# A change to a kernel

A Trainium2 kernel in raw Bass. Each change is traced through the code before it is run; then its result is given, and at the end why.

## The inputs

From the reference program:

~~~python
D_MODEL = 1024
BATCH = 1
SEQ = 512
DEPTH = 1
DEC_BATCH = 8
DEC_SEQ = 1
PAST_LEN = 1024
PAGE_SIZE = 128
HEAD_DIM = 64
POOL_WINDOWS = (2, 4, 8, 16)
POOL_WIDTH = D_MODEL // 4
POOL_GROUP = POOL_WIDTH // len(POOL_WINDOWS)
POOL_STATE = max(POOL_WINDOWS) - 1
NSA_WIDTH = D_MODEL // 2
NSA_HEADS = NSA_WIDTH // HEAD_DIM
NSA_KV_HEADS = 2
NSA_REP = NSA_HEADS // NSA_KV_HEADS
N_BRANCH = 3
CMP_BLOCK = 32
CMP_STRIDE = 16
CMP_HIDDEN = 2 * HEAD_DIM
SEL_BLOCK = 64
SEL_TOPK = 16
CMP_PER_SEL = SEL_BLOCK // CMP_STRIDE
WINDOW = 512
FORCE_BONUS = 1000.0
MEM_LEN = 256
MEM_WIDTH = D_MODEL - POOL_WIDTH - NSA_WIDTH
MEM_HEADS = 4
MEM_HEAD_DIM = MEM_WIDTH // MEM_HEADS
ROPE_DIM = HEAD_DIM // 4
ROPE_THETA = 500000.0
N_EXPERT_GROUPS = 4
EXPERTS_PER_GROUP = 8
TOP_K_INNER = 2
EXPERT_FF = 512
Q_BLOCK = 128
N_KV_SLOTS = 4
NSA_KV_WIDTH = N_BRANCH * 2 * NSA_KV_HEADS * HEAD_DIM
GATE_WIDTH = NSA_HEADS * N_BRANCH
EPS = 1e-6
~~~

The reference program's inputs, by name, type and shape:

~~~text
x_prompt: float32 [1, 512, 1024]
x_sample: float32 [8, 1, 1024]
cache_kv: float32 [1, 80, 128, 4, 2, 64]
cache_win: float32 [1, 8, 512, 2, 2, 64]
state_pool: float32 [1, 8, 15, 256]
cache_mem_kv: float32 [1, 8, 256, 2, 4, 64]
page_table: int32 [8, 8]
mem_prompt: float32 [1, 256, 1024]
g_attn: float32 [1, 1024]
w_in: float32 [1, 1024, 1816]
g_q: float32 [1, 64]
g_k: float32 [1, 3, 64]
pe_cmp: float32 [1, 2, 32, 64]
w_cmp1: float32 [1, 2, 2048, 128]
w_cmp2: float32 [1, 2, 128, 64]
w_pool: float32 [1, 4, 64, 64]
s_pool: float32 [1, 256]
g_mem: float32 [1, 1024]
w_mem_kv: float32 [1, 1024, 512]
g_mq: float32 [1, 64]
g_mk: float32 [1, 64]
g_mix: float32 [1, 1024]
w_out: float32 [1, 1024, 1024]
g_ffn: float32 [1, 1024]
w_router1: float32 [1, 1024, 4]
b_router1: float32 [1, 4]
w_router2: float32 [1, 1024, 4, 8]
b_router2: float32 [1, 4, 8]
w_gate: float32 [1, 4, 8, 1024, 512]
w_up: float32 [1, 4, 8, 1024, 512]
w_down: float32 [1, 4, 8, 512, 1024]
~~~

## The kernel

This version passes the check below. Parts that the changes do not touch are left out, as marked.

~~~python
from contextlib import ExitStack
import concourse.bass as bass
from concourse import mybir
F32 = mybir.dt.float32
BF16 = mybir.dt.bfloat16
I32 = mybir.dt.int32
U32 = mybir.dt.uint32
ALU = mybir.AluOpType
ACT = mybir.ActivationFunctionType
AX = mybir.AxisListType
P = 128
D = 1024
KD = D // P
T = 512
NB = 8
PAST = 1024
PAGE = 128
HD = 64
R, G = 4, 2
H = R * G
MEM = 256
MH = 4
EPS = 1e-6
SCALE = HD ** -0.5
# ... lines 25 to 27 left out
TILES = T // P
ROWS = [P] * TILES + [NB]
# ... lines 30 to 35 stand in the diff
U0, Q0, K0, M0, V0, G0 = 0, 256, 768, 1152, 1408, 1792
# ... lines 37 to 42 stand in the diff
CAP = 64
NTOK = T + NB
# ... lines 45 to 95 left out
        before = ((tout + P - tin < win) & (tout + P - tin > 0)) / np.float32(win)
# ... lines 97 to 130 left out
class Kernel:
    def __init__(self, nc, ins, outs):
        self.nc, self.ins, self.outs = nc, ins, outs
        self.stack = ExitStack()
        self.n_sems, self.stage_sems = 0, []
    def sb(self, name, shape, dt=F32, stack=None):
        return (stack or self.stack).enter_context(self.nc.sbuf_tensor(name, shape, dt))
    def sem(self, name, stack):
        self.n_sems += 1
        s = self.nc.alloc_semaphore(f"{name}_{self.n_sems}")
        if stack is not self.stack:
            self.stage_sems.append(s)
        return s
    def close(self, stage):
        stage.close()
        self.nc.clear_and_free_semaphores(self.stage_sems)
        self.nc.all_engine_barrier()
# ... lines 148 to 153 stand in the diff
        first, sample = 2, 2 + TILES
# ... lines 155 to 171 stand in the diff
        x_in = [S(f"x_in{j}") for j in range(3)]
        dve_step = S("dve_step")
        xn_ready, xT_in_psum, xT_ready, z_in_psum, z_ready = (S(n) for n in (
            "xn_ready", "xT_in_psum", "xT_ready", "z_in_psum", "z_ready"))
        ms_ready, rms_ready, sq_ready, gms_ready, grms_ready, z_done, stored = (S(n) for n in (
# ... lines 177 to 182 stand in the diff
            return memz[:, t, :] if t < first else z[:, t - first, :]
# ... lines 184 to 197 stand in the diff
            sp.dma_start(w_mem[:, :, :], I["w_mem"].rearrange("(p k) n -> p k n", k=KD)).then_inc(wmem_in, 16)
            sp.dma_start(xin[1][0:rows[1], :], xs[1]).then_inc(x_in[1], 16)
            for j in range(4):
                sp.dma_start(early[:, 2 * j:2 * j + 2, :] if j < 3 else late[:, :, :], I["w_in"].rearrange("(p k) n -> p k n", k=KD)[:, 2 * j:2 * j + 2, :]).then_inc(win_in, 16)
                if j == 0:
                    sp.dma_start(g_head[:, :], I["g_head"].partition_broadcast(P)).then_inc(head_in, 16)
                    sp.dma_start(xin[2][0:rows[2], :], xs[2]).then_inc(x_in[2], 16)
            for t in range(3, n_items):
                sp.wait_ge(xn_ready, t - 2)
# ... lines 207 to 222 left out
            for t in range(5):
                r = ROWS[t]
                sp.wait_ge(z_done, first + t + 1)
                if t < TILES:
                    kv, win, at = O["kv_p"], O["win_p"], t * P
                else:
                    kv, win, at = O["kv_s"], None, 0
                dst = kv[at:at + r, :].rearrange("p (b s c) -> p b s c", b=2, s=2)
                sp.dma_start(dst[:, :, 0, :], k3(t, r)[:, 0:2, :]).then_inc(stored, 16)
                sp.dma_start(dst[:, :, 1, :], v3(t, r)[:, 0:2, :]).then_inc(stored, 16)
                if t < TILES:
                    sp.dma_start(win[at:at + r, 0:128], k3(t, r)[:, 2, :]).then_inc(stored, 16)
                    sp.dma_start(win[at:at + r, 128:256], v3(t, r)[:, 2, :]).then_inc(stored, 16)
                else:
                    dst = O["win_s"].rearrange("(b n) c -> b n c", b=NB)[:, T - 1, :]
                    sp.dma_start(dst[:, 0:128], k3(t, r)[:, 2, :]).then_inc(stored, 16)
                    sp.dma_start(dst[:, 128:256], v3(t, r)[:, 2, :]).then_inc(stored, 16)
# ... lines 240 to 248 stand in the diff
            w = (T - 1) * 256
            pool.dma_start(dst[:, 0:w].rearrange("b (a n) -> b a n", a=7), src[:, 256:256 + w].rearrange("b (a n) -> b a n", a=7)).then_inc(self.moved, 16)
# ... lines 251 to 258 stand in the diff
                dve.wait_ge(x_in[t % 3], 16 * (t // 3 + 1))
                if t >= 2:
                    dve.wait_ge(xT_in_psum, t - 1)
                ch.then(nc.vector.tensor_tensor_reduce(xn[0:r, t % 2, :], xin[t % 3][0:r, :], xin[t % 3][0:r, :], 1.0, 0.0,
                                                       ALU.mult, ALU.add, stat[0:r, t, 0:1]))
                nc.vector.tensor_scalar(stat[0:r, t, 1:2], stat[0:r, t, 0:1], 1.0 / D, EPS, ALU.mult, ALU.add).then_inc(ms_ready, 1)
# ... lines 265 to 270 left out
            def heads(t):
                r = rows[t]
                at, n = groups(t)
# ... lines 274 to 300 left out
                nc.vector.tensor_tensor(x2, rot[:, 2, :, :], rot[:, 3, :, :], ALU.add).then_inc(z_done, 1)
            norm(0)
            norm(1)
            for t in range(n_items):
# ... lines 305 to 312 stand in the diff
            def roots(t):
                n = groups(t)[1]
                act.wait_ge(gms_ready, t + 1)
                nc.scalar.activation(gstat[0:rows[t], t, 0:n], gstat[0:rows[t], t, 0:n], ACT.Sqrt).then_inc(grms_ready, 1)
            def take_x(t):
                act.wait_ge(xT_in_psum, t + 1)
                if t >= 2:
                    act.wait_ge(z_in_psum, done(t - 1))
                nc.scalar.copy(xT[:, t % 2, :, 0:rows[t]], pt[:, :, 0:rows[t]]).then_inc(xT_ready, 1)
# ... lines 322 to 324 left out
            for t in range(n_items):
# ... lines 326 to 330 left out
                for a in range(chunks[t]):
                    act.wait_ge(z_in_psum, done(t) + a + 1)
                    dst = memz[:, t, :] if t < first else z[0:r, t - first, a * ZC:(a + 1) * ZC]
                    nc.scalar.copy(dst, in_psum(t, a)).then_inc(z_ready, 1)
                act.wait_ge(z_ready, done(t + 1))
                at, n = groups(t)
                if t >= 2:
# ... lines 338 to 345 stand in the diff
                if t >= 1:
                    pe.wait_ge(xT_ready, t)
                for k in range(KD):
                    ins = nc.tensor.transpose(pt[:, k, 0:r], xn[0:r, t % 2, k:D:KD], self.c(C_ID, r, r))
                ins.then_inc(xT_in_psum, 1)
            def bank_free(t, a):
                if t == first and a < 2:
                    pe.wait_ge(z_ready, a + 1)
                if t > first:
                    pe.wait_ge(z_ready, done(t - 1) + a + 1)
# ... lines 356 to 363 left out
            for t in range(n_items):
# ... lines 365 to 377 left out
                else:
                    for a in range(chunks[t]):
# ... lines 380 to 386 stand in the diff
        if s == NB:
            for c in range(2):
                sp.dma_start(dst[:, c, :, 0:256], self.outs["kv_p"][256 * c:256 * c + 256, 0:256].rearrange("(p t) c -> p t c", t=2)).then_inc(self.kv_in[i % 4], 16)
            return
        src = self.ins["cache_kv"].rearrange("(g p t) c -> g p (t c)", p=64, t=2)
        for pg in range(4):
            at = sp.value_load(self.pages[0:1, bass.ds(s * NB + 4 * hf + pg, 1)], min_val=0, max_val=src.shape[0] - 1)
            half = slice(64 * (pg % 2), 64 * (pg % 2) + 64)
            sp.dma_start(dst[half, pg // 2, :, :].rearrange("p t c -> p (t c)"),
                         src[bass.ds(at, 1), :, :].rearrange("g p c -> (g p) c")).then_inc(self.kv_in[i % 4], 16)
    def half_in(self, eng, i):
        eng.wait_ge(self.kv_in[i % 4], sum(32 if HALVES[j][0] == NB else 64 for j in range(i % 4, i + 1, 4)))
    def stream(self):
        nc, I, O = self.nc, self.ins, self.outs
        st = ExitStack()
# ... lines 402 to 427 stand in the diff
        small_in_psum, q_ready, turned, out_a, out_d, sorted_ = (S(n) for n in (
            "small_in_psum", "q_ready", "turned", "out_a", "out_d", "sorted"))
        hid_in_psum, hx_ready, he_ready, gel_ready, kc_in_psum, vc_in_psum, kc_ready, vc_ready = (S(n) for n in (
            "hid_in_psum", "hx_ready", "he_ready", "gel_ready", "kc_in_psum", "vc_in_psum", "kc_ready", "vc_ready"))
        gate_out, gate_in, gclamp, gexp, gsig = (S(n) for n in ("gate_out", "gate_in", "gclamp", "gexp", "gsig"))
        scored, cs_in_psum, ec, pc, imp_in_psum, es, ps_ready, pT_in_psum, pT_ready, o_in_psum, oT_ready, os_in_psum = (S(n) for n in (
            "scored", "cs_in_psum", "ec", "pc", "imp_in_psum", "es", "ps_ready", "pT_in_psum", "pT_ready", "o_in_psum", "oT_ready", "os_in_psum"))
        ps, z = self.ps, self.z
# ... lines 436 to 442 left out
        slot_of = {s: j % 3 for j, s in enumerate(ORDER)}
# ... lines 444 to 451 left out
        late = self.w_a[:, 2048:6144]
        Vm = [self.w_a[:, at:at + 2048].rearrange("p (b j d) -> p b j d", b=4, j=2) for at in (6144, 0)]
        ssb, swb, smb = late[0:64, 0:1040], late[0:64, 1040:1568], late[0:32, 2400:2656]
        pTw = late[:, 1568:1824].rearrange("p (a b) -> p a b", a=4)
        pTm = late[:, 1824:1888].rearrange("p (a b) -> p a b", a=2)
        pTs = late[:, 1888:2400].rearrange("p (a b) -> p a b", a=8)
        dgn = late[0:64, 2656:2784].rearrange("p (a b) -> p a b", a=2)
        nw = late[0:NB, 2784:2912].rearrange("p (a b) -> p a b", a=2)
# ... lines 460 to 479 stand in the diff
                        src = ps[:, 5, :]
                    nc.vector.tensor_copy(dst, src).then_inc(out_d, 1)
            def gelu(j, q):
                dve.wait_ge(hid_in_psum, 2 * j + q + 1)
# ... lines 484 to 490 stand in the diff
                nc.vector.tensor_tensor(t, t, x, ALU.mult).then_inc(hx_ready, 1)
                dve.wait_ge(he_ready, 2 * j + q + 1)
                nc.vector.scalar_tensor_tensor(x, t, 1.0, x, ALU.add, ALU.mult).then_inc(gel_ready, 1)
            def keep_k(j):
                dve.wait_ge(kc_in_psum, j + 1)
                nc.vector.tensor_copy(kcT[:, 3 * j:3 * j + 3, 0:NC_S], ps[:, 6, 0:3 * NC_S].rearrange("p (s n) -> p s n", s=3)).then_inc(kc_ready, 1)
# ... lines 497 to 508 stand in the diff
                nc.vector.tensor_copy(Q[half, :].rearrange("p (b x) -> p b x", x=72)[:, :, g:g + 2 * R:2],
                                      cmp_[half, 0:32].rearrange("p (r b) -> p b r", r=R))
                for hp in range(2):
                    h = 2 * hp + g
# ... lines 513 to 519 stand in the diff
            def peak(j, rows, src, mark):
                ch.then(nc.vector.tensor_reduce(sst[0:rows, j, 0:1], src, AX.X, ALU.max))
                ch.then(nc.vector.tensor_scalar(sst[0:rows, j, 1:2], sst[0:rows, j, 0:1], -SCALE, None, ALU.mult))
                marks[mark] = ch.n
            def weights(j, rows, probs, gate, mark):
                ch.then(nc.vector.reciprocal(sst[0:rows, j, 3:4], sst[0:rows, j, 2:3]))
# ... lines 526 to 590 left out
            nc.vector.tensor_copy(late[:, 1888:2400], ps[:, 4, :])
# ... lines 592 to 594 left out
            nc.vector.tensor_copy(om, ps[:, 0, :]).then_inc(oT_ready, 1)
# ... lines 596 to 606 stand in the diff
            for b in range(NB):
                sp.dma_start(Vw[:, b, :, :], srcw[b, :, :, 128:256]).then_inc(v_in, 16)
            for u in range(2):
# ... lines 610 to 619 stand in the diff
            nc.gpsimd.memset(imp[:, :, :], 0.0).then_inc(zeroed, 1)
            def sort(i):
                s, hf = HALVES[i]
                self.half_in(pool, i)
# ... lines 624 to 641 stand in the diff
            for i in range(3, 6):
                sort(i)
            pool.wait_ge(gate_out, 16)
            with nc.allow_non_contiguous_dma("192 gates"):
                for b in range(NB):
                    pool.dma_start(g64[H * b:H * b + H, :], self.gate_dram[b].rearrange("(q c) -> c q", q=3)).then_inc(gate_in, 16)
            for i in range(6, len(HALVES)):
# ... lines 649 to 656 stand in the diff
                act.dma_start(winK[:, b % 2, :, :], srcw[b, :, :, 0:128]).then_inc(wk_in[b % 2], 16)
# ... lines 658 to 670 stand in the diff
                    nc.scalar.copy(dst, src).then_inc(out_a, 1)
                if s + 2 < NB:
                    act.wait_ge(turned, first[s] + 8)
                    load(s + 2)
# ... lines 675 to 681 stand in the diff
                tanh(j, 0)
# ... lines 683 to 688 left out
            nc.scalar.activation(smb[:, :], smb[:, :], ACT.Exp, bias=sst[0:32, 1, 1:2], scale=SCALE,
                                 accum_out=sst[0:32, 1, 2:3]).then_inc(es, 1)
            act.wait_ge(steps_d, marks["wmax"])
            nc.scalar.activation(swb[:, 1:513], swb[:, 1:513], ACT.Exp, bias=sst[:, 2, 1:2], scale=SCALE,
                                 accum_out=sst[:, 2, 2:3]).then_inc(es, 1)
            tanh(2, 1)
            act.wait_ge(steps_d, marks["cmax"])
            nc.scalar.activation(scb[:, 0:NC_S], scb[:, 0:NC_S], ACT.Exp, bias=sst[:, 0, 1:2], scale=SCALE,
                                 accum_out=sst[:, 0, 2:3]).then_inc(es, 1)
# ... lines 698 to 709 stand in the diff
                    pe.wait_ge(out_d if n % 2 else out_a, n // 2)
                dst = ps[:, 4 + n % 2, :]
# ... lines 712 to 730 left out
            def small():
                for r in range(R):
                    nc.tensor.transpose(cmp_[:, 8 * r:8 * r + 8], z[0:NB, smp, Q0 + 128 * r:Q0 + 128 * r + 128], ident(NB))
                for j in range(2):
                    nc.tensor.transpose(cmp_[:, 32 + 8 * j:40 + 8 * j], z[0:NB, smp, M0 + 128 * j:M0 + 128 * j + 128], ident(NB))
                for j in range(2):
                    ins = nc.tensor.transpose(cmp_[:, 48 + 8 * j:56 + 8 * j], z[0:NB, smp, K0 + 128 * (j + 1):K0 + 128 * (j + 2)], ident(NB))
                ins.then_inc(small_in_psum, 1)
            def compress(j, q, taps):
                if taps[0] == 0:
                    last = ORDER[3 * j + 2]
                    upto = first[last] + min(4, units[last])
                    pe.wait_ge(out_a, upto // 2)
# ... lines 744 to 756 stand in the diff
            def score(s, part):
                q = Q[:, 64 * s:64 * s + 64]
# ... lines 759 to 767 left out
                elif part == 2:
                    for a in range(2):
                        nc.tensor.matmul(misc[64:96, 128:384], Qm[:, a, 32 * s:32 * s + 32], KmT[:, a, :], **add)
                else:
                    for a in range(2):
                        ins = nc.tensor.matmul(misc[0:64, 64 + a:65 + a], q, kTn[:, a, s:s + 1], **add)
# ... lines 774 to 789 stand in the diff
                    turn(s, u)
                    if before is not None:
                        score(before, u)
                if s == NB:
                    score(before, 2)
# ... lines 795 to 800 stand in the diff
                if j in (4, 7):
# ... lines 802 to 827 left out
            at = lambda b, n: slice(32 * (b % 4), 32 * (b % 4) + n)
# ... lines 829 to 857 left out
            for n, (src, bank, wide) in enumerate(((oa, 4, 128), (om, 5, 256))):
                for c in range(H if n == 0 else MH):
                    for u in range(2):
# ... lines 861 to 866 stand in the diff
        w, RG = self.w_b, 2 * D + 256 + 36
# ... lines 868 to 875 left out
        I, consts_in, wout_in, x_in = self.ins, self.mix_consts_in, self.wout_in, self.x4_in
# ... lines 877 to 886 left out
    def attend(self):
        nc, I, O = self.nc, self.ins, self.outs
        st = ExitStack()
        S = lambda n: self.sem(n, st)
        ps, z, o = self.ps, self.z, self.o
# ... lines 892 to 900 left out
        zb = self.sb("zb2", [1, 512], BF16, stack=st)
        mz_in, gclamp, gexp, steps, zeroed, turned, out_a, out_d = (S(n) for n in (
# ... lines 903 to 919 left out
        block = st.enter_context(nc.Block("attend"))
        @block.sync
        def _(sp):
            for j in range(2):
                sp.dma_start(mz[:, j, :], O["mem_p"][j * P:(j + 1) * P, :]).then_inc(mz_in, 16)
            self.load_mix(sp)
        @block.gpsimd
        def _(pool):
            nc.gpsimd.memset(zb[:, :], 0.0).then_inc(zeroed, 1)
        @block.tensor
        def _(pe):
# ... lines 931 to 982 left out
            def value(u):
# ... lines 984 to 992 left out
                for j in range(2):
# ... lines 994 to 1003 left out
                    else:
                        v = V0 + 128 * (1 if kind == "sel" else 2) + 64 * j
                        for i, r in enumerate(rs):
                            c = 2 * r + j
                            for k in range(t + 1):
                                at = 128 * ((t + 1) * i + k)
# ... lines 1010 to 1030 left out
        def _(dve):
# ... lines 1032 to 1109 left out
        def _(act):
# ... lines 1111 to 1115 left out
            def exp(u):
# ... lines 1117 to 1125 left out
                else:
                    n = shape(u)[0]
                    for i in range(2 * n):
                        ins = nc.scalar.activation(pr[:, i // n, i % n, :], sc[:, i // n, i % n, :], ACT.Exp, bias=stt[:, u % 2, 1, i:i + 1],
                                                   scale=SCALE, accum_out=stt[:, u % 2, 2, i:i + 1])
# ... lines 1131 to 1149 left out
    def mix(self):
        nc, I, O = self.nc, self.ins, self.outs
        st = ExitStack()
        S = lambda n: self.sem(n, st)
        ps, z, o = self.ps, self.z, self.o
# ... lines 1155 to 1163 left out
        junk = self.sb("junk4", [P, 512], stack=st)
# ... lines 1165 to 1175 left out
        stored = [S(f"h_stored{j}") for j in range(2)]
# ... lines 1177 to 1185 left out
        block = st.enter_context(nc.Block("mix"))
        @block.sync
        def _(sp):
            for u in range(3):
                self.load_unit(sp, u)
            sp.wait_ge(u_kept, 2)
            for u in range(6, 8):
                self.load_unit(sp, u)
            for t in range(NT):
                r = ROWS[t]
                if t == NT - 1:
                    sp.wait_ge(h_in_psum, TILES + 4)
                    for u in range(3, 5):
                        self.load_unit(sp, u)
                sp.wait_ge(hn_ready, t + 1)
                sp.dma_start(self.hn_dram[t * P:t * P + r, :], hn[0:r, t % 2, :]).then_inc(stored[t % 2], 16)
                sp.dma_start(O["y"][t * P:t * P + r, :], h[0:r, t % 2, :]).then_inc(stored[t % 2], 16)
                if t + 2 < NT:
                    sp.wait_ge(stored[t % 2], 32 * (t // 2 + 1))
                    sp.dma_start(xin[0:ROWS[t + 2], t % 2, :], I["x"][(t + 2) * P:(t + 2) * P + ROWS[t + 2], :]).then_inc(x_in[t % 2], 16)
            sp.wait_ge(stored[0], 32 * ((NT + 1) // 2))
            sp.wait_ge(stored[1], 32 * (NT // 2))
            sp.wait_ge(l_out, NT)
            self.load_unit(sp, 5)
        @block.gpsimd
        def _(pool):
            nc.gpsimd.tensor_copy(zu[:, 0:TILES, :], z[:, 0:TILES, U0:U0 + 256]).then_inc(u_kept, 1)
            nc.gpsimd.tensor_copy(zu[0:NB, TILES, :], z[0:NB, TILES, U0:U0 + 256]).then_inc(u_kept, 1)
            nc.gpsimd.memset(one[:, :, :, :], 0.0).then_inc(cleared, 1)
            nc.gpsimd.memset(cnt[:, :, :], 0.0).then_inc(cleared, 1)
            nc.gpsimd.memset(lg[:, :, :], 0.0).then_inc(cleared, 1)
            pool.wait_ge(table_ready, 1)
            pool.wait_ge(stored[0], 32 * ((NT + 1) // 2))
            pool.wait_ge(stored[1], 32 * (NT // 2))
            pool.wait_ge(l_in_psum, NT)
            for p in range(2):
                self.gather(pool, p)
        @block.tensor
        def _(pe):
# ... lines 1225 to 1332 left out
        def _(act):
# ... lines 1334 to 1366 left out
        def _(dve):
# ... lines 1368 to 1387 left out
            def norm_mix(t):
# ... lines 1389 to 1394 left out
                parts = ((zu[0:r, t, :], 0, 256), (ot[0:r, 0:512], 256, 512), (ot[0:r, 512:768], 768, 256))
# ... lines 1396 to 1554 left out
    def experts(self):
        nc, I, O = self.nc, self.ins, self.outs
        st = ExitStack()
        S = lambda n: self.sem(n, st)
        ps, xg, xg_in, unit_in = self.ps, self.xg, self.xg_in, self.unit_in
# ... lines 1560 to 1562 left out
        xT = self.sb("xTe", [P, 2, KD, 2 * CAP], stack=st)
# ... lines 1564 to 1582 left out
        block = st.enter_context(nc.Block("experts"))
        @block.sync
        def _(sp):
            for u in range(8, NU):
                if u >= RING:
                    n, m = (u - RING) // 3, (u - RING) % 3
                    if m == 0:
                        sp.wait_ge(gate_done, 2 * n + 2)
                    elif m == 1:
                        sp.wait_ge(up_done, 2 * n + 2)
                    else:
                        sp.wait_ge(y_in_psum, 2 * n + 2)
                self.load_unit(sp, u)
            with needed(sp):
                sp.wait_ge(y_in_psum, 2 * NEXP)
                vg, vu = (I[w].rearrange("(e p k) f -> e p k f", p=P, k=KD) for w in ("w_gate", "w_up"))
                vd = I["w_down"].rearrange("(e h p j) d -> e p h j d", h=2, p=P, j=KF // 2)
                with sp.Fori(0, NOVER) as j:
                    sp.wait_ge(tile_free, j + 1)
                    e = sp.value_load(self.over_e[0:1, bass.ds(j, 1)], min_val=0, max_val=NEXP - 1)
                    for u, v in enumerate((vg, vu)):
                        sp.dma_start(self.gate_or_up(u), v[bass.ds(e, 1), :, :, :].rearrange("e p k f -> (e p) k f")).then_inc(o_w_in, 16)
                    sp.dma_start(self.down_half(2), vd[bass.ds(e, 1), :, :, :, :].rearrange("e p h j d -> (e p) h j d")).then_inc(o_w_in, 16)
        @block.gpsimd
        def _(pool):
            pool.wait_ge(x_turned, 2)
            self.gather(pool, 2)
            for n in range(NEXP):
                if n % 2 == 0 and n // 2 + 3 < NEXP // 2:
                    pool.wait_ge(x_turned, n + 4)
                    self.gather(pool, n // 2 + 3)
                pool.wait_ge(y_copied, n + 1)
                if n >= 1:
                    pool.wait_ge(y_out, 16 * n)
                scatter(pool, n, n % 2, y_out)
            pool.wait_ge(self.moved, 32)
            pool.wait_ge(y_out, 16 * NEXP)
            with needed(pool):
                pool.wait_ge(x_turned, NEXP)
                pool.wait_ge(y_copied, NEXP)
                pool.sem_inc(tile_free, 1)
                for j in range(NOVER):
                    n = NEXP + j
                    pool.indirect_dma_start(out=xg[0:CAP, 0, :], out_offset=None, in_=self.hn_dram,
                                            in_offset=bass.IndirectOffsetOnAxis(ap=self.over_rows[:, j:j + 1].bitcast(U32), axis=0),
                                            bounds_check=NTOK - 1, oob_is_err=False).then_inc(o_xg_in, 16)
                    pool.wait_ge(o_y_ready, j + 1)
                    scatter(pool, n, 0, o_y_out)
                    pool.wait_ge(o_y_out, 16 * (j + 1))
                    pool.sem_inc(tile_free, 1)
        @block.tensor
        def _(pe):
            def turn(out, rows, chunks):
                m, w = rows.shape
                ident = self.consts[0:m, C_ID:C_ID + m]
                for k in range(chunks):
                    dst, src = ps[:, out, m * k:m * k + m], rows[:, k:w:chunks]
# ... lines 1640 to 1717 left out
        def _(dve):
# ... lines 1719 to 1752 left out
        def _(act):
            def tanh(n):
                act.wait_ge(gate_done, n * 2 + 2)
                if n >= 2:
                    act.wait_ge(hh_ready, n - 1)
                nc.scalar.activation(gc[:, n % 2, :], ps[0:2 * CAP, n % 2, 0:FH], ACT.Tanh, scale=0.5).then_inc(ge_ready, 1)
            def take_y(n):
                act.wait_ge(y_in_psum, n * 2 + 2)
                if n >= 2:
                    act.wait_ge(y_out, 16 * (n - 1))
                nc.scalar.activation(yb[:, n % 2, :], ps[0:2 * CAP, 6 + n % 2, :], ACT.Copy, scale=self.slot_w[:, n:n + 1]).then_inc(y_copied, 1)
            tanh(0)
            for n in range(1, NEXP):
                tanh(n)
                take_y(n - 1)
            take_y(NEXP - 1)
            with needed(act):
                act.wait_ge(y_out, 16 * NEXP)
                with act.Fori(0, NOVER) as j:
                    act.wait_ge(o_gate_up, j + 1)
                    nc.scalar.activation(gc[:, 0, :], ps[:, 0, 0:FH], ACT.Tanh, scale=0.5).then_inc(o_ge, 1)
                    act.wait_ge(o_y_psum, j + 1)
                    nc.scalar.activation(yb[:, 0, :], ps[:, 6, :], ACT.Copy, scale=self.slot_w[:, bass.ds(j + NEXP, 1)]).then_inc(o_y_ready, 1)
        self.close(st)
    def run(self):
        nc = self.nc
        sb = self.sb
        with self.stack:
            self.moved = self.sem("moved", self.stack)
            self.pages = sb("pages", [1, NB * NB], I32)
            self.pe_pos = sb("pe_pos", [P, 2, 16])
# ... lines 1784 to 1791 left out
            self.ps = self.stack.enter_context(nc.psum_tensor("ps", [P, 8, 512], F32))
# ... lines 1793 to 1801 left out
            self.xg = sb("xg", [P, 2, D])
            self.over_e = sb("over_e", [1, NOVER], I32)
            self.n_over = sb("n_over", [1, 1], I32)
            self.z = sb("z", [P, TILES + 1, ZW])
# ... lines 1806 to 1818 stand in the diff
                    self.mix()
            self.experts()
def kernel(**inputs):
# ... lines 1822 to 1834 left out
    arrays = {
# ... lines 1836 to 1841 left out
        "g_head": np.concatenate([np.tile(f["g_q"][0], H), np.repeat(f["g_k"][0][:, None], G, 1).reshape(-1),
# ... lines 1843 to 1863 left out
    ins = {k: nc.dram_tensor(f"in_{k}", v.shape, mybir.dt.from_np(v.dtype), kind="ExternalInput").ap() for k, v in arrays.items()}
# ... lines 1865 to 1873 left out
~~~

## The check

Each version is built for the chip and then run in the instruction-level simulator with its race detector on. The run must end, and the outputs must be finite and agree with the reference within bounds. A version can fail by a data race, a semaphore race, a deadlock, NaN or inf, wrong values, a read of memory that it has not written, or a refusal by the build. The simulator fills memory that was never written with NaN and refuses most reads of bytes that still belong to an earlier tile.

## Change 1, to the kernel above

~~~diff
--- before.py
+++ after.py
@@ -30,6 +30,7 @@
 NC_P = T // 16 - 1
 NC_S = PAST // 16 - 1
 NSEQ = NB + 1
+N_ITEMS = 2 + TILES + 1
 ORDER = [0, 1, NB] + list(range(2, NB))
 HALVES = [(s, hf) for s in ORDER for hf in range(2 if s < NB else 1)]
 KP = ORDER.index(NB)
@@ -37,6 +38,7 @@
 ZW = 1816
 ZC = ZW // 4
 NG = (V0 - Q0) // HD
+FRONT = 2 * ZW + 2 * KD * P + 3 * (V0 - Q0) + HD * MH + 4 * N_ITEMS + 4 * D
 NEXP = 32
 FF = 512
 KF = FF // P
@@ -148,6 +150,12 @@
         self.stage_sems = []
     def c(self, at, n, rows=P):
         return self.consts[0:rows, at:at + n]
+    def front_parts(self, sizes):
+        parts, at = [], 0
+        for n in sizes:
+            parts.append(self.front[:, at:at + n])
+            at += n
+        return parts
     def project(self):
         nc, I, O = self.nc, self.ins, self.outs
         st = ExitStack()
@@ -155,17 +163,16 @@
         n_items = sample + 1
         rows = [P, P] + ROWS
         early = self.w_b[:, 0:6 * ZW].rearrange("p (k n) -> p k n", n=ZW)
-        late = self.sb("w_in", [P, KD - 6, ZW], stack=st)
+        late, xT, junk, g_head, stat, xn, g_rows = self.front_parts(
+            (2 * ZW, 2 * KD * P, 2 * (V0 - Q0), V0 - Q0 + HD * MH, n_items * 4, 2 * D, 2 * D))
+        late = late.rearrange("p (k n) -> p k n", n=ZW)
+        xT = xT.rearrange("p (j k n) -> p j k n", j=2, k=KD)
+        junk, xn, g_rows = (a.rearrange("p (j n) -> p j n", j=2) for a in (junk, xn, g_rows))
+        stat = stat.rearrange("p (t n) -> p t n", n=4)
         w_in = [early[:, k, :] for k in range(6)] + [late[:, k, :] for k in range(KD - 6)]
         w_mem = self.raw[:, 2:4, :, :, :].rearrange("p s a b c -> p (s a b) c")
-        g_rows = self.sb("g_rows", [P, 2, D], stack=st)
-        g_head = self.sb("g_head", [P, V0 - Q0 + HD * MH], stack=st)
         xin2 = self.xg
         xin = [xin2[:, 0, :], xin2[:, 1, :], self.w_b[:, 6 * ZW:6 * ZW + D]]
-        xn = self.sb("xn", [P, 2, D], stack=st)
-        xT = self.sb("xT", [P, 2, KD, P], stack=st)
-        junk = self.sb("junk", [P, 2, V0 - Q0], stack=st)
-        stat = self.sb("stat", [P, n_items, 4], stack=st)
         gstat = self.w_b[:, 6 * ZW + D:6 * ZW + D + n_items * NG].rearrange("p (t n) -> p t n", n=NG)
         S = lambda n: self.sem(n, st)
         consts_in, gains_in, head_in, win_in, wmem_in = S("consts_in"), S("gains_in"), S("head_in"), S("win_in"), S("wmem_in")
@@ -177,6 +184,7 @@
             "ms_ready", "rms_ready", "sq_ready", "gms_ready", "grms_ready", "z_done", "stored"))
         pz, pt = self.pz, self.pt
         z = self.z
+        self.norm_done, self.turned_x, self.z_made, self.z_kept, self.heads_done, self.stored = xn_ready, xT_in_psum, z_in_psum, z_ready, z_done, stored
         memz = self.raw[:, 0, 0, :, :]
         xs = [I["mem"][j * P:(j + 1) * P, :] for j in range(2)] + [I["x"][t * P:t * P + ROWS[t], :] for t in range(5)]
         def zt(t):
@@ -184,14 +192,13 @@
         def groups(t):
             return (0, MH) if t < first else (Q0, NG)
         chunks = [1, 1] + [4] * (TILES + 1)
+        self.z_chunks = sum(chunks)
         done = lambda t: sum(chunks[:t])
         def in_psum(t, a):
             if t < first:
                 return pz[:, t, :]
             return pz[:, a, 0:ZC] if t < sample else pz[32 * a:32 * a + NB, a, 0:ZC]
-        block = st.enter_context(nc.Block("project"))
-        @block.sync
-        def _(sp):
+        def sync(sp):
             sp.dma_start(xin[0][0:rows[0], :], xs[0]).then_inc(x_in[0], 16)
             sp.dma_start(self.consts[:, :], I["consts"]).then_inc(consts_in, 16)
             sp.dma_start(g_rows[:, :, :], I["g_rows"].partition_broadcast(P)).then_inc(gains_in, 16)
@@ -240,9 +247,7 @@
                     sp.dma_start(O["pool_s"].rearrange("(b n) c -> b n c", b=NB)[:, STATE - 1, :],
                                  z[0:NB, t, U0:U0 + 256]).then_inc(stored, 16)
             sp.dma_start(O["pool_p"], z[P - STATE:P, TILES - 1, U0:U0 + 256]).then_inc(stored, 16)
-            sp.wait_ge(stored, 16 * (2 + 4 * TILES + 5 + 1))
-        @block.gpsimd
-        def _(pool):
+        def gpsimd(pool):
             pool.wait_ge(win_in, 64)
             src = I["cache_win"].rearrange("(b n) c -> b (n c)", b=NB)
             dst = O["win_s"].rearrange("(b n) c -> b (n c)", b=NB)
@@ -251,8 +256,7 @@
             src = I["state_pool"].rearrange("(b n) c -> b (n c)", b=NB)
             dst = O["pool_s"].rearrange("(b n) c -> b (n c)", b=NB)
             pool.dma_start(dst[:, 0:(STATE - 1) * 256], src[:, 256:STATE * 256]).then_inc(self.moved, 16)
-        @block.vector
-        def _(dve):
+        def vector(dve):
             ch = Chain(dve, dve_step)
             def norm(t):
                 r = rows[t]
@@ -305,8 +309,7 @@
                 if t + 2 < n_items:
                     norm(t + 2)
                 heads(t)
-        @block.scalar
-        def _(act):
+        def scalar(act):
             def root(t):
                 act.wait_ge(ms_ready, t + 1)
                 nc.scalar.activation(stat[0:rows[t], t, 2:3], stat[0:rows[t], t, 1:2], ACT.Sqrt).then_inc(rms_ready, 1)
@@ -338,8 +341,7 @@
                     act.wait_ge(z_done, t - 1)
                 nc.scalar.activation(junk[0:r, t % 2, 0:n * HD], zt(t)[0:r, at:at + n * HD], ACT.Square).then_inc(sq_ready, 1)
                 roots(t)
-        @block.tensor
-        def _(pe):
+        def tensor(pe):
             def turn(t):
                 r = rows[t]
                 pe.wait_ge(xn_ready, t + 1)
@@ -380,7 +382,8 @@
                         bank_free(t, a)
                         for k in range(KD):
                             product(t, a, k)
-        self.close(st)
+        st.close()
+        return sync, gpsimd, vector, scalar, tensor
     def load_half(self, sp, i):
         s, hf = HALVES[i]
         dst = self.raw[:, i % 4, :, :, :]
@@ -402,26 +405,23 @@
         S = lambda n: self.sem(n, st)
         raw, w1 = self.raw, self.w1
         kvc = self.xg.rearrange("p u (c a t d) -> p u c a t d", c=2, a=4, t=2)
-        winK = self.sb("winK", [P, 2, 4, 128], stack=st)
-        memK = self.sb("memK", [P, 2, 2, 256], stack=st)
-        XT = self.sb("XT", [P, 2, 3, G, 8, 64], stack=st)
-        KsT = self.sb("KsT", [P, 1024], stack=st)
-        KwT = self.sb("KwT", [P, 512], stack=st)
-        KmT = self.sb("KmT", [P, 2, 256], stack=st)
-        w2 = self.sb("w2", [P, 2, 64], stack=st)
-        w2pad = self.sb("w2pad", [P, G, 128], stack=st)
-        hbias = self.sb("hbias", [P, 2], stack=st)
         NG3 = 3 * G * NC_S
-        gx = self.sb("gx", [P, 2, NG3], stack=st)
-        gt = self.sb("gt", [P, 2, NG3], stack=st)
+        xk, KsT, KwT, KmT, gxk, _, xv, gxv, _, Q, Qm, w2, w2pad, imp, scb, sst, kTn, gat, g64, hbias, zb, _, winK, memK = self.front_parts(
+            (3072, 1024, 512, 512, NG3, 182, 3072, NG3, 290, NB * 72, 2 * NB * 36, 128, 256, 96, 64, 16, 16, 24, 3, 2, 256, 35, 1024, 1024))
+        XT = [a.rearrange("p (s g r m) -> p s g r m", s=3, g=G, r=8) for a in (xk, xv)]
+        gx = [gxk, gxv]
+        gt = self.os_buf[:, 0:2 * NG3].rearrange("p (q n) -> p q n", q=2)
+        KmT = KmT.rearrange("p (a n) -> p a n", a=2)
+        winK = winK.rearrange("p (u j c) -> p u j c", u=2, j=4)
+        memK = memK.rearrange("p (u j c) -> p u j c", u=2, j=2)
+        Qm = Qm.rearrange("p (a n) -> p a n", a=2)
+        w2, w2pad, kTn = (a.rearrange("p (q n) -> p q n", q=2) for a in (w2, w2pad, kTn))
+        scb, gat, g64 = scb[0:64, :], gat[0:NB, :], g64[0:64, :]
+        sst = sst[0:64, :].rearrange("p (a b) -> p a b", a=4)
+        imp = imp[0:64, :].rearrange("p (a b) -> p a b", a=6)
+        zb = zb[0:1, :].bitcast(BF16)
         Vs = self.w_b[:, 0:8192].rearrange("p (b c t d) -> p b c t d", b=NB, c=4, t=2)
         Vw = self.w_b[:, 8192:12288].rearrange("p (b c d) -> p b c d", b=NB, c=4)
-        Q = self.sb("Q", [P, NB * 72], stack=st)
-        Qm = self.sb("Qm", [P, 2, NB * 36], stack=st)
-        kTn = self.sb("kTn", [P, 2, NB], stack=st)
-        zb = XT[0:1, 0, 0, 0, :, :].rearrange("p r m -> p (r m)")[:, 0:256].bitcast(BF16)
-        gat = self.sb("gat", [NB, 24], stack=st)
-        g64 = self.sb("g64", [64, 3], stack=st)
         wk_in, mk_in = ([S(f"{n}_in{j}") for j in range(2)] for n in ("wk", "mk"))
         v_in, w_in_, zeroed, steps_d, vs_ready, xt_cleared, pe_ready = (S(n) for n in (
             "v_in", "cmp_w_in", "zeroed", "stream_dve", "vs_ready", "xt_cleared", "pe_ready"))
@@ -460,20 +460,14 @@
         oa, om = late[:, 2912:3168], late[:, 3168:3680]
         pTc = late[0:64, 3680:3744]
         zb2 = late[0:1, 3744:4000].bitcast(BF16)
-        scb = self.sb("scb", [64, 64], stack=st)
-        sst = self.sb("sst", [64, 4, 4], stack=st)
-        imp = self.sb("imp", [64, 6, 16], stack=st)
-        block = st.enter_context(nc.Block("stream"))
         marks = {}
-        @block.vector
-        def _(dve):
+        def vector(dve):
             ch = Chain(dve, steps_d)
-            dve.wait_ge(zeroed, 6)
             def out(s):
                 for u in range(1, units[s], 2):
                     dve.wait_ge(turned, first[s] + u + 1)
                     if u < 4:
-                        dst = XT[:, u % 2, slot_of[s], :, :, 32 * (u // 2):32 * (u // 2) + 32]
+                        dst = XT[u % 2][:, slot_of[s], :, :, 32 * (u // 2):32 * (u // 2) + 32]
                         src = ps[:, 5, :].rearrange("p (g m r) -> p g r m", g=G, r=8)
                     else:
                         dst = KsT[:, 512:1024] if u == 5 else KmT[:, :, :].rearrange("p a n -> p (a n)")
@@ -484,7 +478,7 @@
                 if j == 0:
                     at = (2 * G) * NC_S + NC_P + 1
                     ch.then(nc.vector.tensor_copy(hbias[:, q:q + 1], ps[:, 6 + q, at:at + 1]))
-                x, t = gx[:, q, :], gt[:, q, :]
+                x, t = gx[q], gt[:, q, :]
                 ch.then(nc.vector.tensor_scalar(x, ps[:, 6 + q, 0:NG3], hbias[:, q:q + 1], None, ALU.add))
                 ch.then(nc.vector.tensor_tensor(t, x, x, ALU.mult))
                 ch.then(nc.vector.tensor_scalar(t, t, 0.044715, 1.0, ALU.mult, ALU.add))
@@ -497,12 +491,15 @@
             def keep_v(j):
                 dve.wait_ge(vc_in_psum, j + 1)
                 nc.vector.tensor_copy(vc[0:NC_S, 3 * j:3 * j + 3, :], ps[0:NC_S, 7, 0:384].rearrange("p (s n) -> p s n", s=3)).then_inc(vc_ready, 1)
+            dve.wait_ge(self.heads_done, N_ITEMS)
+            out(0)
+            dve.wait_ge(zeroed, 6)
             nc.vector.tensor_scalar(gat[:, :], z[0:NB, smp, G0:G0 + 24], -80.0, None, ALU.max).then_inc(gclamp, 1)
-            dve.wait_ge(small_in_psum, 1)
             dve.wait_ge(w_in_, 16)
             nc.vector.tensor_scalar(w2pad[:, 0, 0:64], w2[:, 0, :], 0.5, None, ALU.mult)
             nc.vector.tensor_scalar(w2pad[:, 1, 64:128], w2[:, 0, :], 0.5, None, ALU.mult)
             nc.vector.tensor_scalar(w2[:, 1, :], w2[:, 1, :], 0.5, None, ALU.mult)
+            dve.wait_ge(small_in_psum, 1)
             nc.vector.tensor_copy(kTn[:, :, :], cmp_[:, 48:64].rearrange("p (a b) -> p a b", a=2))
             for g in range(G):
                 half = slice(64 * g, 64 * g + 64)
@@ -513,7 +510,6 @@
                     ins = nc.vector.tensor_copy(Qm[half, hp, :].rearrange("p (b x) -> p b x", x=36)[:, :, h:h + 1],
                                                 cmp_[half, 32 + 8 * hp:40 + 8 * hp].unsqueeze(2))
             ins.then_inc(q_ready, 1)
-            out(0)
             dve.wait_ge(gexp, 1)
             ch.then(nc.vector.tensor_scalar(gat[:, :], gat[:, :], 1.0, None, ALU.add))
             nc.vector.reciprocal(gat[:, :], gat[:, :]).then_inc(gsig, 1)
@@ -596,11 +592,13 @@
             dve.wait_ge(os_in_psum, 1)
             nc.vector.tensor_copy(self.o_s[:, 0:512], ps[0:NB, 4, :])
             nc.vector.tensor_copy(self.o_s[:, 512:768], ps[0:NB, 5, 0:256])
-        @block.sync
-        def _(sp):
+        def sync(sp):
+            sp.wait_ge(self.turned_x, N_ITEMS)
             sp.dma_start(w2[:, :, :], I["w_cmp2"].rearrange("q p n -> p q n")).then_inc(w_in_, 16)
             for i in range(4, len(HALVES)):
                 half_free(sp, i - 4)
+                if HALVES[i][0] == NB:
+                    sp.wait_ge(self.stored, 16 * (2 + 4 * TILES + 5 + 1))
                 self.load_half(sp, i)
             srcw = I["cache_win"].rearrange("(b p j) c -> b p j c", b=NB, j=4)
             srcm = I["cache_mem"].rearrange("(b p j) c -> b p j c", b=NB, j=2)
@@ -610,10 +608,10 @@
                 half_free(sp, len(HALVES) - 2 + u)
                 for b in range(4):
                     sp.dma_start(Vm[u][:, b, :, :], srcm[4 * u + b, :, :, 256:512]).then_inc(v_in, 16)
-        @block.gpsimd
-        def _(pool):
+        def gpsimd(pool):
+            pool.wait_ge(self.turned_x, N_ITEMS)
             nc.gpsimd.memset(zb, 0.0).then_inc(zeroed, 1)
-            nc.gpsimd.memset(Q[:, :], 0.0).then_inc(zeroed, 1)
+            nc.gpsimd.memset(Q, 0.0).then_inc(zeroed, 1)
             nc.gpsimd.memset(Qm[:, :, :], 0.0).then_inc(zeroed, 1)
             nc.gpsimd.memset(w2pad[:, :, :], 0.0).then_inc(zeroed, 1)
             nc.gpsimd.memset(scb[:, :], 0.0).then_inc(zeroed, 1)
@@ -624,18 +622,25 @@
                 if i >= 2:
                     r, h = HALVES[i - 2]
                     pool.wait_ge(turned, first[r] + 2 * h + 2)
+                else:
+                    pool.wait_ge(self.norm_done, N_ITEMS)
                 for c in range(2):
                     ins = nc.gpsimd.tensor_copy(kvc[:, i % 2, c, :, :, :], raw[:, i % 4, c, :, 0:256].rearrange("p t (a d) -> p a t d", a=4))
                 ins.then_inc(sorted_, 1)
                 if s < NB:
+                    if i == 0:
+                        pool.wait_ge(self.z_made, self.z_chunks)
                     nc.gpsimd.tensor_copy(Vs[:, s, 2 * hf:2 * hf + 2, :, :].rearrange("p c t d -> p (c t) d"),
                                           raw[:, i % 4, :, :, 384:512].rearrange("p c t d -> p (c t) d")).then_inc(vs_ready, 1)
             sort(0)
             sort(1)
-            nc.gpsimd.memset(XT[:, :, 2, :, :, 32:64].rearrange("p q g r m -> p q (g r) m"), 0.0).then_inc(xt_cleared, 1)
-            pool.wait_ge(xt_cleared, 1)
+            pool.wait_ge(self.heads_done, N_ITEMS)
+            for q in range(2):
+                nc.gpsimd.memset(XT[q][:, 2, :, :, 32:64], 0.0).then_inc(xt_cleared, 1)
+            pool.wait_ge(xt_cleared, 2)
             pool.wait_ge(self.w1_in, 32)
-            nc.gpsimd.tensor_copy(XT[:, :, 2, 0, :, 32:34], self.pe_pos[:, :, :].rearrange("p q (a r) -> p q r a", r=8)).then_inc(pe_ready, 1)
+            for q in range(2):
+                nc.gpsimd.tensor_copy(XT[q][:, 2, 0, :, 32:34], self.pe_pos[:, q, :].rearrange("p (a r) -> p r a", r=8)).then_inc(pe_ready, 1)
             sort(2)
             pool.wait_ge(gsig, 1)
             pool.dma_start(self.gate_dram, gat[:, :]).then_inc(gate_out, 16)
@@ -649,8 +654,7 @@
                 sort(i)
             pool.wait_ge(turned, NUNIT)
             nc.gpsimd.memset(zb2, 0.0).then_inc(zeroed, 1)
-        @block.scalar
-        def _(act):
+        def scalar(act):
             srcw = I["cache_win"].rearrange("(b p j) c -> b p j c", b=NB, j=4)
             srcm = I["cache_mem"].rearrange("(b p j) c -> b p j c", b=NB, j=2)
             def load(b):
@@ -658,13 +662,11 @@
                 act.dma_start(memK[:, b % 2, :, :], srcm[b, :, :, 0:256]).then_inc(mk_in[b % 2], 16)
             load(0)
             load(1)
-            act.wait_ge(gclamp, 1)
-            nc.scalar.activation(gat[:, :], gat[:, :], ACT.Exp, scale=-1.0).then_inc(gexp, 1)
             def out(s):
                 for u in range(0, units[s], 2):
                     act.wait_ge(turned, first[s] + u + 1)
                     if u < 4:
-                        dst = XT[:, u % 2, slot_of[s], :, :, 32 * (u // 2):32 * (u // 2) + 32]
+                        dst = XT[u % 2][:, slot_of[s], :, :, 32 * (u // 2):32 * (u // 2) + 32]
                         src = ps[:, 4, :].rearrange("p (g m r) -> p g r m", g=G, r=8)
                     else:
                         dst, src = KsT[:, 0:512] if u == 4 else KwT[:, :], ps[:, 4, :]
@@ -675,7 +677,10 @@
             def tanh(j, q):
                 act.wait_ge(hx_ready, 2 * j + q + 1)
                 nc.scalar.activation(gt[:, q, :], gt[:, q, :], ACT.Tanh, scale=0.7978845608028654).then_inc(he_ready, 1)
-            for s in ORDER[0:3]:
+            out(0)
+            act.wait_ge(gclamp, 1)
+            nc.scalar.activation(gat[:, :], gat[:, :], ACT.Exp, scale=-1.0).then_inc(gexp, 1)
+            for s in ORDER[1:3]:
                 out(s)
             for j in range(2):
                 a, b, c = ORDER[3 * j + 3:3 * j + 6]
@@ -698,12 +703,8 @@
             act.wait_ge(steps_d, marks["smax"])
             nc.scalar.activation(ssb[:, 0:1025], ssb[:, 0:1025], ACT.Exp, bias=sst[:, 3, 1:2], scale=SCALE,
                                  accum_out=sst[:, 3, 2:3]).then_inc(es, 1)
-        @block.tensor
-        def _(pe):
+        def tensor(pe):
             ident = lambda n, at=0: self.consts[at:at + n, C_ID + at:C_ID + at + n]
-            pe.wait_ge(zeroed, 6)
-            for a in range(4):
-                nc.tensor.matmul(ps[:, a, :], zb[0:1, 0:128], zb[0:1, :], start=True, stop=False, skip_group_check=True)
             def turn(s, u):
                 n = first[s] + u
                 if n >= 2:
@@ -744,13 +745,13 @@
                     pe.wait_ge(out_d, upto // 2)
                     if j == 0:
                         pe.wait_ge(self.w1_in, 32)
-                        pe.wait_ge(pe_ready, 1)
+                        pe.wait_ge(pe_ready, 2)
                         pe.wait_ge(q_ready, 1)
                     else:
                         pe.wait_ge(kc_ready if q == 0 else vc_ready, j)
                 for l in taps:
                     ins = nc.tensor.matmul(ps[:, 6 + q, 0:NG3], w1[:, q, l, :],
-                                           XT[:, q, :, :, l % 8, l // 8:l // 8 + NC_S].rearrange("p s g m -> p (s g) m"), start=(l == 0), stop=(l == 15))
+                                           XT[q][:, :, :, l % 8, l // 8:l // 8 + NC_S].rearrange("p s g m -> p (s g) m"), start=(l == 0), stop=(l == 15))
                 if l == 15:
                     ins.then_inc(hid_in_psum, 1)
             add = dict(start=False, stop=False, skip_group_check=True)
@@ -774,16 +775,15 @@
                     ins.then_inc(scored, 1)
             def blocks_k(j):
                 pe.wait_ge(gel_ready, 2 * j + 1)
-                gk = gx[:, 0, :].rearrange("p (s g n) -> p g s n", s=3, g=G)
+                gk = gx[0].rearrange("p (s g n) -> p g s n", s=3, g=G)
                 for g in range(G):
                     ins = nc.tensor.matmul(ps[:, 6, 0:3 * NC_S], w2pad[:, g, :], gk[:, g, :, :], start=(g == 0), stop=(g == 1))
                 ins.then_inc(kc_in_psum, 1)
             def blocks_v(j):
                 pe.wait_ge(gel_ready, 2 * j + 2)
                 for c in range(3 * G):
-                    ins = nc.tensor.matmul(ps[0:NC_S, 7, 64 * c:64 * c + 64], gx[:, 1, NC_S * c:NC_S * c + NC_S], w2[:, 1, :], start=True, stop=True)
+                    ins = nc.tensor.matmul(ps[0:NC_S, 7, 64 * c:64 * c + 64], gx[1][:, NC_S * c:NC_S * c + NC_S], w2[:, 1, :], start=True, stop=True)
                 ins.then_inc(vc_in_psum, 1)
-            small()
             for j, s in enumerate(ORDER):
                 before = None if j == 0 or ORDER[j - 1] == NB else ORDER[j - 1]
                 for u in range(min(4, units[s])):
@@ -795,6 +795,13 @@
                     score(before, 3)
                 for u in range(4, units[s]):
                     turn(s, u)
+                if j == 0:
+                    pe.wait_ge(zeroed, 6)
+                    pe.wait_ge(self.z_kept, self.z_chunks)
+                    for a in range(4):
+                        nc.tensor.matmul(ps[:, a, :], zb[0:1, 0:128], zb[0:1, :], start=True, stop=False, skip_group_check=True)
+                    pe.wait_ge(self.heads_done, N_ITEMS)
+                    small()
                 if j in (2, 5):
                     compress(j // 3, 0, range(16))
                     compress(j // 3, 1, range(16))
@@ -861,6 +868,31 @@
                         v = src[:, wide * u + (64 * (c % 2) if n == 0 else 64 * c):][:, 0:64]
                         ins = nc.tensor.matmul(ps[0:NB, bank, 64 * c:64 * c + 64], self.c(C_SEL + NB * (8 * u + c), NB), v, start=(u == 0), stop=(u == 1))
             ins.then_inc(os_in_psum, 1)
+        st.close()
+        return sync, gpsimd, vector, scalar, tensor
+    def project_and_stream(self, st):
+        project, stream = self.project(), self.stream()
+        block = st.enter_context(self.nc.Block("project_and_stream"))
+        @block.vector
+        def _(dve):
+            project[2](dve)
+            stream[2](dve)
+        @block.sync
+        def _(sp):
+            project[0](sp)
+            stream[0](sp)
+        @block.gpsimd
+        def _(pool):
+            project[1](pool)
+            stream[1](pool)
+        @block.scalar
+        def _(act):
+            project[3](act)
+            stream[3](act)
+        @block.tensor
+        def _(pe):
+            project[4](pe)
+            stream[4](pe)
         self.close(st)
     def alloc_mix(self, stack):
         sb = lambda *a: self.sb(*a, stack=stack)
@@ -1806,13 +1838,15 @@
             flat = self.z[:, :, :].rearrange("p t c -> p (t c)")
             self.units = [w[:, UNIT * j:UNIT * j + UNIT] for w in (self.w_a, self.w_b) for j in range(3)] + [flat[:, UNIT * j:UNIT * j + UNIT] for j in range(2)]
             with ExitStack() as front:
-                self.o_s = sb("o_s", [NB, 768], stack=front)
+                self.os_buf = sb("os_buf", [P, 768], stack=front)
+                self.o_s = self.os_buf[0:NB, :]
                 with ExitStack() as blocks:
                     self.kcv = sb("kcv", [P, NSEQ * 192], stack=blocks)
                     self.kcT = self.kcv[:, 0:NSEQ * 64].rearrange("p (s n) -> p s n", s=NSEQ)
                     self.vc = self.kcv[0:64, NSEQ * 64:].rearrange("p (s n) -> p s n", s=NSEQ)
-                    self.project()
-                    self.stream()
+                    with ExitStack() as st:
+                        self.front = sb("front", [P, FRONT], stack=st)
+                        self.project_and_stream(st)
                     self.o = sb("o", [P, TILES, 768], stack=blocks)
                     self.alloc_mix(blocks)
                     self.attend()
~~~

### Trace

1. The diff, in order.
- Constants: `N_ITEMS` = 2+4+1 = 7, and `FRONT`.
- `front_parts`: slices of one buffer, `self.front`.
- `project`: seven tiles become slices; semaphores are exported on `self`; block bodies become returned functions; the final `stored` wait and the close with its barrier go.
- `stream`: all its tiles become slices of the same bytes; `XT` and `gx` become lists; `gt` moves to `os_buf`; `zb` gets its own bytes.
- Vector: `out(0)` comes first, after a `heads_done` wait, and the `zeroed` and `small_in_psum` waits move.
- Sync: `turned_x` and `stored` waits.
- Pool: waits on `turned_x`, `norm_done`, `z_made`, `heads_done`; the memset and the `pe_pos` copy are split in two.
- Scalar: `out(0)` goes before the gate Exp.
- Tensor: the bank 0..3 clears and `small()` go after the turns of sequence 0.
- `project_and_stream`: one block, vector first. `run`: `os_buf`, `front`.

2. Layout in floats. `FRONT` = 3632+2048+3456+256+28+4096 = 13516. Project: `late` 0–3632, `xT` –5680, `junk` –7984, `g_head` –9392, `stat` –9420, `xn` –11468, `g_rows` –13516. Stream, with NG3 = 3·2·63 = 378: `xk` 0–3072, `KsT` –4096, `KwT` –4608, `KmT` –5120, `gxk` –5498, pad –5680, `xv` –8752, `gxv` –9130, pad –9420, `Q` –9996, `Qm` –10572, `w2` –10700, `w2pad` –10956, `imp` –11052, `scb` –11116, `sst` –11132, `kTn` –11148, `gat` –11172, `g64` –11175, `hbias` –11177, `zb` –11433, pad –11468, `winK` –12492, `memK` –13516. Both end exactly at 13516. With `os_buf` at 768, the footprint equals the old project stage's.

3. Can `winK`/`memK` land in `g_rows` too early? The DMAs leave the ACT queue after project's last `roots(6)`, which has `act.wait_ge(gms_ready, t + 1)` = 7. Vector emits `norm(6)` before `heads(6)`, and `take_x(6)` waits `xT_in_psum` 7, which follows `xn_ready` 7. All gain reads are over.

4. `xn` bytes: the pool memsets of `zb`, `Q`, `Qm`, `w2pad`, `scb`, `imp` follow `pool.wait_ge(self.turned_x, N_ITEMS)`. That count comes from the last transpose of item 6, the last reader of `xn`. The `w2` DMA has the same wait on sync. Vector writes `gat` only after `zeroed` 6, and exactly six memsets precede it. Nothing remains open here.

5. `late` and `xT`: ACT writes `XT[0]` after `turned` 1. PE reaches `turn(0,0)` only after all project products; matmuls complete in program order by the Trainium skill's TensorE page, so `turned` stands behind their reads. `KsT`, `KwT`, `KmT` and `gxk` also come after a `turned` or later PE increment. ACT's own writes of `xT` preceded `xT_ready`, needed by the products.

6. `junk` and `g_head`: vector's `out(0)` writes `XT[1]` after `dve.wait_ge(self.heads_done, N_ITEMS)`. ACT's Square into `junk` is tied in by `sq_ready` before `heads(6)` ends, though the consuming line is left out. The pool memset of slot 2 in `XT[1]` is 7728–8752, across both buffers, and also waits for `heads_done` 7. For `XT[0]`, slot 2 is 2048–3072 of `late`, freed by the `z_made` wait in `sort(0)`.

7. `z_chunks` = 1+1+4·5 = 22. Does `z_in_psum` reach it? The existing waits use `done(t) + a + 1`, whose last value is 18+3+1 = 22. `Vs` occupies `w_b[0:8192]`, inside `early` (0–10896), whose readers are those products; pool waits for 22 at i = 0. `kvc` is `xg`, last read by the norms; `norm_done` 7 guards both i = 0 and i = 1. `Vw` reaches 12288, over the third x slot and `gstat`. Sync gets there after `half_free` calls for late halves; the body of `half_free` is not printed, but freeing half 2 or later must follow `sort(2)`, itself behind `heads_done`.

8. PSUM: are the first turns safe? `turn` writes bank 4+n%2 with no `out_a`/`out_d` wait for n < 2. If `pt` lies there, `take_x(6)` has finished, since item 6's products need `xT`. The definitions of `pz` and `pt` are left out. The new code guards banks 0..3 with `pe.wait_ge(self.z_kept, self.z_chunks)`, which fits `pz` in 0..3. Clears still precede `small()` and all scores (first at j = 1), so flag order is kept. `small()` reads finished rows, by `heads_done` 7.

9. The removed `stored` wait: 16·(2+16+5+1) = 384. HALVES is (0,0),(0,1),(1,0),(1,1),(8,0),…, so i = 4 is the NB half and the first in stream's loop; the same count is awaited before it reads `kv_p`. Halves 0..3 are loaded inside the unprinted project lines, unchanged. Stream writes no `z`, so pending stores from it are not overwritten.

10. Deadlock? Sequence 0 turns need sorts 0 and 1 (project semaphores and `kv_in`), ACT's loads, and `out_a`/`out_d`. ACT runs `out(0)` with no gate wait ahead; vector runs `out(0)` with none either. Then vector passes `zeroed` 6, gives `gclamp`, waits for `w_in_` and `small_in_psum`. PE gives `small` after its eighth turn, ACT gives `gexp`, vector gives `gsig`. Pool's `sort(2)` comes before its `gsig` wait, so PE's j = 1 turns are fed. `q_ready` precedes `out(1)`, and scores of 0 wait for it. No cycle appears.

11. Split operations: two memsets meet `pool.wait_ge(xt_cleared, 2)`, two copies meet `pe.wait_ge(pe_ready, 2)`. The memset view has three free dimensions (2,8,32), like the old one after its merge. The copy is [P,8,2] on both sides. In the compress view, s step 1024 and g step 512 merge, 2·512. `gt` needs 756 of 768 floats; `o_s` is written over it by vector after `os_in_psum`, following the last gelu.

12. Python order: `marks` is filled by vector, which runs first in `project_and_stream`. Both sets of semaphores stay in `stage_sems` until one close; the names listed come to well under the 256 on the core, of which some are reserved. Inner `st.close()` frees nothing printed, as every printed `self.sb` on it has gone. The moved `small_in_psum` wait still precedes the first read of `cmp_`; the lines now ahead of it need only `zeroed` and `w_in_`, both awaited.

13. No fault was met. The riskiest new access is the early write of `XT[1]` over `junk` and `g_head`, closed by `dve.wait_ge(self.heads_done, N_ITEMS)`. Next is the turn into banks 4 and 5 before the ACT copies of `pz` end, which rests on the unprinted bank split. The forecast is that the version passes, with the remaining doubt on the unprinted PSUM map and `half_free`.

Verdict before the run: it passes the check (chance of passing: 84 in 100).

### Result

The version passed the check. It also gave the right result on a Trainium2 chip.

## Why change 1 passed

A near version failed with a data race:

~~~text
RaceCondition: Single-core race (core 0)
WRITE(front) without proper synchronization with prior op READ(front) which is DVE instruction #99, but this WRITE is only synchronized with DVE instructions through #98.
Prior Instruction I-223 : DVE TensorTensor wait:S[dve_step_38]>=45 out=[dt.float32@z_set+7520:[[9080, 8], [64, 14], [1, 8]]] in=[dt.float32@front_set+5680:[[13516, 8], [1, 112]], dt.float32@front_set+5792:[[13516, 8], [1, 112]]] op=AluOpType.subtract 
Current Instruction I-226 : DVE TensorCopy wait:S[turned_64]>=2 out=[dt.float32@front_set+5680:[[13516, 128], [64, 16], [1, 32]]] in=[dt.float32@ps_set+2560:[[4096, 128], [256, 2], [1, 8], [8, 32]]]  update:S[out_d_66]++1
~~~

From that version to this one:

~~~diff
--- before.py
+++ after.py
@@ -492,4 +492,5 @@
                 dve.wait_ge(vc_in_psum, j + 1)
                 nc.vector.tensor_copy(vc[0:NC_S, 3 * j:3 * j + 3, :], ps[0:NC_S, 7, 0:384].rearrange("p (s n) -> p s n", s=3)).then_inc(vc_ready, 1)
+            dve.wait_ge(self.heads_done, N_ITEMS)
             out(0)
             dve.wait_ge(zeroed, 6)
~~~

The easiest place to break is vector's first `out(0)` copy. `XT[1]` starts at float 5680 of `front`, exactly where project's `junk` starts. Slot 0 covers 5680–6704, inside `junk` half 0 (5680–6832). Item 6 uses that half, because t % 2 is 0.

The near version lacked `dve.wait_ge(self.heads_done, N_ITEMS)` before `out(0)`. Its message names both sides. DVE TensorTensor #99 reads `front` at 5680 and 5792 on 8 partitions and writes `z` at 7520 = 4·1816 + 256, in 14 heads of 64 columns: the q and k columns of the sample rows. This is the rotary subtract of `heads(6)`. The TensorCopy that waits only for `turned` >= 2 writes 5680 onward and was ordered only through DVE #98. Both run on the vector queue, and the message shows that the checker does not take queue order as that ordering.

`heads_done` is `z_done`, which `heads(6)` raises on the later `tensor_tensor` that writes `x2`. Waiting for 7 therefore puts the subtract's reads first. The rule is the message's. The Trainium skill's VectorE page measures same-engine read-after-write. Before the change, `self.close(st)` with its barrier separated the two stages.

The trace in hindsight. The forecast was right. Step 6 decided it: it quoted the very line whose absence raced.

Step 10 is false in "so PE's j = 1 turns are fed". Sequence 1 has halves 2 and 3, and `sort(3)` stands after `pool.wait_ge(gsig, 1)`. There is still no cycle, since `gsig` needs `small()` and ACT's `out(0)`, both placed before sequence 1.

Step 13 is false in "the early write of `XT[1]` over `junk` and `g_head`". Vector's `out(0)` write stays in 5680–6704, and `g_head` starts at 7984. Only slot 2 reaches it, and the memset there is held by pool's own `heads_done` wait.

Steps 7 and 8 rested on the unprinted `half_free` and PSUM map. The pass settles both for the checker.

To carry over. When two stages lose the barrier between them and share bytes, check each first write of the new stage against the old stage's last readers, those on the same engine included. Require a semaphore wait, or on the same engine a wait or an explicit drain, that covers the last reader.
